# A change to a kernel

A Trainium2 kernel in Tile. Each change is traced through the code before it is run; then its result is given, and at the end why.

## The inputs

From the reference program:

~~~python
D_MODEL = 1024
BATCH = 1
SEQ = 512
DEPTH = 2
N_A = DEPTH // 2
N_B = DEPTH - N_A
N_VRES = max(N_A - 1, 0)
HEAD_DIM = 64
N_HEADS = D_MODEL // HEAD_DIM
D_FF = 4 * D_MODEL
DECAY_LORA = 64
AAA_LORA = 64
MV_LORA = 32
GATE_LORA = 160
Q_BLOCK = 128
N_MOD = 6
NORM_EPS = 1e-6
GN_EPS = 64e-5
L2_EPS = 1e-12
CTX_LEN = 256
GRID_W = 64
N_MIXERS = 2
EXPAND = 2
D_INNER = EXPAND * D_MODEL
MLSTM_HEADS = 4
MLSTM_HEAD_DIM = D_INNER // MLSTM_HEADS
CHUNK = 64
CONV_K = 3
FOURIER_GROUPS = 8
FOURIER_GROUP_DIM = D_INNER // FOURIER_GROUPS
N_MLSTM_LAYERS = (DEPTH + 1) // 2
N_FOURIER_LAYERS = DEPTH // 2
LAST_MLSTM = ((DEPTH - 1) // N_MIXERS) * N_MIXERS
EPS = 1e-6
H = MLSTM_HEADS
DH = MLSTM_HEAD_DIM
_drawn_inputs = setup_inputs
def setup_inputs(seed=0):
    out = dict(first_inputs(seed))
    for name, value in second_inputs(seed + 1).items():
        if name != "x":
            out[name + "_2"] = value
    return out
def setup_inputs(seed=0):
    import zlib
    import numpy as np
    out = dict(_drawn_inputs(seed))
    spreads = {}
    factors = {'rw_w1': 8.0,
     'rw_w2': 8.0,
     'rw_kk': 3.925,
     'rw_ka': 3.745,
     'rw_lnw': 4.175,
     'rw_lnb': 6.234,
     'kv_norm_g': 8.0,
     'kv_mod_b': 8.0,
     'kv_kg': 8.0,
     'fx_qg': 8.0,
     'm_conv_b_2': 2.97,
     'm_b_i_2': 8.0}
    for name, (base, spread) in spreads.items():
        noise = np.random.default_rng([zlib.crc32(name.encode()), seed]).standard_normal(out[name].shape)
        drawn = base * np.exp(spread * noise) if base else spread * noise
        out[name] = __import__('jax').numpy.asarray(drawn.astype(out[name].dtype))
    for name, factor in factors.items():
        out[name] = (out[name] * factor).astype(out[name].dtype)
    return out
~~~

## The kernel

This version passes the check below. Parts that the changes do not touch are left out, as marked.

~~~python
from itertools import chain
from contextlib import ExitStack, contextmanager, nullcontext
import numpy as np
import concourse.bass as bass
import concourse.tile as tile
from concourse import mybir
F32 = mybir.dt.float32
F32R = mybir.dt.float32r
BF16 = mybir.dt.bfloat16
F16 = mybir.dt.float16
U8 = mybir.dt.uint8
AF = mybir.ActivationFunctionType
# ... lines 13 to 18 left out
T = 512
# ... lines 20 to 29 left out
    ident = np.eye(128, dtype=np.float32)
# ... lines 31 to 34 left out
    c128 = np.concatenate([ident, bd, strict, incl, neg_up, neg_up.T], 1)
# ... lines 36 to 50 left out
class Net:
    def __init__(self, tc, st, A):
        self.tc, self.nc, self.A, self.st = tc, tc.nc, A, st
        self.cp = st.enter_context(tc.tile_pool(name="const", bufs=1))
        self.wp = st.enter_context(tc.tile_pool(name="wts", bufs=2))
# ... lines 56 to 63 left out
    def phase(self, name, slots, banks, side=None):
        tc = self.tc
        with ExitStack() as st:
            pool = st.enter_context(tc.tile_pool(name=name, bufs=1, side=side, reuse_waits="tile"))
            mine = [(self.slots, t, (pool, n)) for t, n in slots.items()]
            if banks:
                pp = st.enter_context(tc.tile_pool(name=name + "_ps", bufs=1, space=PSUM, side=side, reuse_waits="tile"))
                mine += [(self.banks, t, (pp, n)) for t, n in banks.items()]
            self.pools.append(pool)
            for where, t, e in mine:
                where.setdefault(t, []).append(e)
            yield
            self.pools.remove(pool)
            for where, t, e in mine:
                where[t].remove(e)
# ... lines 79 to 84 left out
        before = users(self.tabled)
# ... lines 86 to 94 left out
    def slot(self, shape=(128, 512), dt=F32, tag="a"):
        tag = self.alias.get(tag, tag)
        pool, n = self.slots[tag][-1]
        return pool.tile(list(shape), dt, tag=tag, name=tag, bufs=n)
    def fixed(self, shape, dt=F32, name="fix"):
        self._n += 1
        return self.pools[-1].tile(list(shape), dt, name=f"{name}{self._n}", bufs=1)
    def act(self, w, dt=F32):
        return self.slot((128, w), dt, tag="c" if w < 512 and self.slots.get("c") else "a")
    def bank(self, shape=(128, 512), dt=F32, tag="p"):
        pool, n = self.banks[tag][-1]
        return pool.tile(list(shape), dt, tag=tag, name=tag, bufs=n)
    def const(self, shape, dt=F32, name=None):
        self._n += 1
        return self.cp.tile(list(shape), dt, name=f"{name or 'k'}{self._n}")
    def token(self, n):
        return self.cp.tile([128, n], F32, tag="token", name="token", bufs=12)
    def small(self, shape, dt=F32, tag="s", bufs=4):
        pool, n = (self.slots.get(tag) or [(self.pools[-1], bufs)])[-1]
        return pool.tile(list(shape), dt, tag=tag, name=tag, bufs=n)
    def split(self, src, w=512):
        nc = self.nc
        h, l = self.act(w, F32R), self.act(w, F32R)
        nc.scalar.copy(h, src)
        nc.vector.tensor_tensor(l, src, h.bitcast(F32), op=ALU.subtract)
        return h, l
    def split_into(self, h, l, src):
        nc = self.nc
        nc.scalar.copy(h, src)
        nc.vector.tensor_tensor(l, src, h.bitcast(F32), op=ALU.subtract)
        return h, l
    def mm3(self, out, a, b, start, stop):
        mm = self.nc.tensor.matmul
        mm(out, a[0], b[0], start=start, stop=False)
        mm(out, a[0], b[1], start=False, stop=False)
        mm(out, a[1], b[0], start=False, stop=stop)
    def weights(self, src, nk, nn):
        nc = self.nc
        s = self.wp.tile([128, nk, nn], F32, tag="ws", name="ws", bufs=3)
        nc.sync.dma_start(s, src.rearrange("(k p) n -> p k n", p=128))
        h = self.wp.tile([128, nk, nn], F32R, tag="wh", name="wh")
        l = self.wp.tile([128, nk, nn], F32R, tag="wl", name="wl")
        i = nc.scalar.copy(h, s)
        k = nc.vector.tensor_tensor(l, s, h.bitcast(F32), op=ALU.subtract)
        if self.hold:
            self.after(i.ins, self.hold[0].ins.name)
            self.after(k.ins, self.hold[1].ins.name)
            self.hold = None
        return h, l
    def after(self, i, name):
        self.tc.add_manual_dep(i, name, mybir.DependencyInfo(mybir.DependencyClass.NoSync, mybir.DependencyReason.DATA), reason="order")
    def linear_halves(self, pairs, src, cols, evac, steps, whole=False, tags=("p",), w=None):
        nk, (c0, c1) = len(pairs), cols
        nj = (c1 - c0) // 128
        wh, wl = w or self.weights(src[:, c0:c1], nk, c1 - c0)
# ... lines 150 to 164 left out
    def linear(self, groups, src, cols, evac, nn=2048, late=False, then=lambda: None):
        nk = len(groups[0][0])
# ... lines 167 to 178 left out
        for c0 in range(n0, n1, nn):
# ... lines 180 to 183 left out
            for _, w in groups:
                half = None
                for j in range(nj):
                    if w <= 256 and nj <= 2:
                        half = self.bank((128, 2, 256)) if half is None else half
# ... lines 189 to 191 left out
            for k0 in range(0, nk, kstep):
                fetch()
                wh, wl = ahead.pop(0)
                cut = kstep - 2 if c0 == n0 and late else kstep
                for ks in (range(cut), range(cut, kstep)):
                    for j in range(nj):
                        m = min(128, cn - j * 128)
                        sl = slice(j * 128, j * 128 + m)
# ... lines 200 to 207 left out
    def flush(self):
        post, self.post = self.post, []
        for f in post:
            f()
    def linear_tok(self, pairs, src, cols, ntt, evac, between=iter(())):
        nk = len(pairs)
        for c0 in range(cols[0], cols[1], 256):
            wh, wl = self.weights(src[:, c0:c0 + 256], nk, 256)
            for tt in range(ntt):
                p = self.bank((128, 256))
                sl = slice(tt * 128, tt * 128 + 128)
                for k in range(nk):
                    xh, xl = pairs[k]
                    self.mm3(p, (xh[:, sl], xl[:, sl]), (wh[:, k], wl[:, k]), start=(k == 0), stop=(k == nk - 1))
                evac(tt, (c0 - cols[0]) // 256, p)
            next(between, None)
# ... lines 224 to 230 stand in the diff
        self.ones = self.one_row[:, 0:128]
        self.zero8 = self.const([128, 8], name="zero")
        nc.gpsimd.memset(self.zero8, 0.0)
        self.eps = {}
        for n, e in ((1e-6, 1e-6), (64e-5, 64e-5), ("ln", float(10.0 * np.log(2.0)))):
# ... lines 236 to 249 stand in the diff
        nc.vector.tensor_copy(self.lev, lv)
        self.neg16 = self.const([128, 2, 128], BF16, name="neg")
        nc.vector.tensor_copy(self.neg16, c[:, 4:6])
        self.id_bf = self.const([128, 128], BF16, name="idb")
        nc.vector.tensor_copy(self.id_bf, self.ident)
        self.id_h4 = self.const([128, 4, 128], F16, name="idh4")
        nc.vector.tensor_copy(self.id_h4, self.ident.unsqueeze(1).to_broadcast([128, 4, 128]))
        self.id_h = self.id_h4[:, 0]
        self.sel = self.const([32, 40], name="sel")
# ... lines 259 to 263 left out
        self.quads = self.const([128, 32], name="quads")
        nc.vector.tensor_tensor(self.quads, c[:, 0, 0:32], c[:, 0, 32:64], op=ALU.add)
        for k in (64, 96):
# ... lines 267 to 319 stand in the diff
    def PW(self, name, j, n):
        cols = self.pcol[name][j:j + n]
        out, i = [], 0
        while i < n:
            k = i
            while k + 1 < n and cols[k + 1][0] is cols[i][0]:
                k += 1
            out.append((i, k - i + 1, cols[i][0][:, cols[i][1]:cols[k][1] + 1]))
            i = k + 1
        return out
    def silu_cols(self):
        nc = self.nc
        self.ca = {}
# ... lines 333 to 337 left out
    def matvec(self, src, bias, outs):
        nc = self.nc
        acc = [self.slot((128, 1024), tag="ma") for _ in outs]
# ... lines 341 to 343 left out
        for k in range(0, 8, step):
            s = self.slot((128, 1, 1024), tag="mb") if own else self.stage([128, 2, 1024])
            nc.sync.dma_start(s, src[k * 128:(k + step) * 128].rearrange("(k p) n -> p k n", p=128))
            for i in range(step):
                for (cn, _), a in zip(outs, acc):
                    cc = self.ca[cn][:, k + i:k + i + 1]
# ... lines 350 to 358 left out
        for a in acc:
            t = self.slot((128, 1024), tag="mb") if own else self.stage([128, 1024])
            nc.vector.transpose(t, a)
            r = self.small([128, 8, 4], tag="mr", bufs=2)
# ... lines 363 to 365 left out
        for (cn, dst), r in zip(outs, rs):
            p = self.bank((128, 8), tag=self.bgbank)
            for q in range(4):
                nc.tensor.matmul(p[32 * q:32 * q + 32], self.quads, r[:, :, q], start=True, stop=True)
# ... lines 370 to 403 stand in the diff
            outs = []
            for cn, name in names:
                t = self.const([128, 8], name="v")
                outs.append((cn, t))
            yield from self.matvec(src[:, i * 1024:i * 1024 + 1024], (bias, bi * 8), outs)
            for (_, name), (_, t) in zip(names, outs):
                if add:
                    self.add1(t)
                self.vec[name] = t
            yield
# ... lines 414 to 432 left out
        for _ in range(self.bg_on):
# ... lines 434 to 436 left out
        while name not in self.vec:
# ... lines 438 to 453 left out
        nc.scalar.activation(y, x, AF.Ln, scale=ln_scale)
        nc.scalar.activation(y, y, AF.Exp, scale=-0.5, bias=bias)
# ... lines 456 to 490 left out
        nc.scalar.activation(y, p, AF.Ln, scale=1.0 / 1024, bias=self.eps[1e-6])
        nc.vector.tensor_scalar(x, p, 1.0 / 1024, 1e-6, op0=ALU.mult, op1=ALU.add)
        nc.scalar.activation(y, y, AF.Exp, scale=-0.5)
# ... lines 494 to 497 left out
        R = self.ss[0][:, 2]
# ... lines 499 to 505 left out
    def rstd_of(self, p, n):
        nc = self.nc
        x, r, t = (self.token(p.shape[-1]) for _ in range(3))
        nc.scalar.activation(r, p, AF.Ln, scale=1.0 / n, bias=self.eps[1e-6])
        nc.vector.tensor_scalar(x, p, 1.0 / n, 1e-6, op0=ALU.mult, op1=ALU.add)
        nc.scalar.activation(r, r, AF.Exp, scale=-0.5)
        self.newton(r, x, t)
        return r
    def spread(self, r, w=512, tag="p"):
        return self.over_ones(self.diag(r, w), w, tag)
    def diag(self, r, w):
        ntt = w // 128
# ... lines 518 to 523 left out
        R = self.bank((128, w), tag=tag)
        self.nc.tensor.matmul(R, self.ones, dg, start=True, stop=True)
        return R
    def rstd(self, xs, w=512):
        nc = self.nc
        n = len(xs)
        ntt = w // 128
        acc = None
        for k, x in enumerate(xs):
            sq = self.act(w)
            nc.scalar.activation(sq, x, AF.Square)
            if acc is None:
                acc = sq
            else:
                a2 = self.act(w)
                (nc.vector if k >= n - 2 else nc.gpsimd).tensor_tensor(a2, acc, sq, op=ALU.add)
                acc = a2
        p = self.bank((128, ntt))
        for tt in range(ntt):
            nc.tensor.matmul(p[:, tt:tt + 1], acc[:, tt * 128:tt * 128 + 128], self.ones[:, 0:1], start=True, stop=True)
        return self.spread(self.rstd_of(p, 128 * n), w)
    def add_to(self, xs, j, p, gt, norm=True, hf=None):
# ... lines 546 to 551 left out
    def add_linear(self, xs, gt, pairs, src, tags=("p",)):
        nk = len(pairs)
# ... lines 554 to 557 left out
        self.linear_halves(pairs, src, (n, 1024), lambda j, hf, p: self.add_to(xs, n // 128 + j, p, gt, True, hf),
                           self.first_half((1, 0, 4) if nk == 8 else (1, 1, 0)), tags=tags, w=w[0])
    def modulated(self, pairs, xs, R, A, sh, ts=slice(0, 512)):
        nc = self.nc
        us = {}
        for j in range(len(xs) + 2):
            if j < len(xs):
                u = us[j] = self.act(ts.stop - ts.start)
                nc.vector.scalar_tensor_tensor(u, xs[j][:, ts], A[:, j:j + 1], R, op0=ALU.mult, op1=ALU.mult)
            j -= 2
            if j >= 0:
                h, l = (t[:, ts] for t in pairs[j])
# ... lines 570 to 592 stand in the diff
            o = self.wp.tile([128, 1024], F32, tag="ws", name="ws", bufs=3)
            for half in range(2):
                p = self.bank()
                for q in range(4):
                    nc.tensor.transpose(p[:, q * 128:q * 128 + 128], xs[half * 4 + q][:, tt * 128:tt * 128 + 128], self.ident)
                (nc.scalar.copy if half else nc.vector.tensor_copy)(o[:, half * 512:half * 512 + 512], p)
            nc.sync.dma_start(dst[tt * 128:(tt + 1) * 128], o)
    def mlp(self, xs, A, sh, gt, up, down, last, hook):
        nc = self.nc
        hs = [(self.slot(dt=F32R), self.slot(dt=F32R)) for _ in range(8)]
        steps = self.second_half(lambda R, ts: self.modulated(hs, xs, R, A, sh, ts))
        for q in range(4):
# ... lines 605 to 621 left out
            else:
                self.linear([(hid, 512)], src, (0, 1024), lambda j, pp: self.add_to(xs, j, pp[0], gt, q == 3 and last), late=True)
    def dram(self, shape, name):
        return self.dr.tile(list(shape), F32, name=name)
    def reload(self, ap, shape=(128, 512)):
        t = self.slot(shape)
        self.nc.sync.dma_start(t, ap)
        return t
    def save(self, ap, t):
# ... lines 631 to 722 stand in the diff
            cs = self.slot(tag="h")
            nc.vector.tensor_tensor_scan(cs, self.seg, sg, 0.0, op0=ALU.mult, op1=ALU.add)
            cs4 = cs.rearrange("p (c h t) -> p c h t", c=4, h=2)
            mid = self.small([128, 4], tag="mid", bufs=8)
            nc.gpsimd.tensor_copy(mid, cs4[:, :, 0, 63])
# ... lines 728 to 734 stand in the diff
        with self.table():
            for c0 in range(0, 8, 2):
                ks = {}
                cols = (c0 * 128, c0 * 128 + 256)
                def ev_k(j, pp):
                    a, cs, mid = rate[c0 + j], cum[c0 + j], mids[c0 + j]
                    j += c0
                    s1, k = self.slot(), self.slot()
                    nc.scalar.activation(s1, pp[0], AF.Square, scale=self.P("rw_kk", j))
                    nc.scalar.copy(k, pp[0])
                    ex = self.slot((128, 4, 129), tag="ex")
# ... lines 746 to 762 left out
                    nc.vector.scalar_tensor_tensor(s1, k, self.P("rw_kk", j), y, op0=ALU.mult, op1=ALU.mult)
# ... lines 764 to 787 left out
        nc, d, src = self.nc, self.rwd, self.A["rw_wo"][0]
# ... lines 789 to 798 left out
        def evac(c0, pp):
            for q in range(2):
                self.add_to(xs, c0 // 128 + q, pp[q], gt)
        early = []
        for c0 in (0, 256):
# ... lines 804 to 808 left out
        for _, w, pp in early:
            products(w, pp, [6])
        for _ in tail:
            pass
        ys[7] = self.split(self.y7)
        for c0, w, pp in early:
# ... lines 815 to 888 left out
        for n, src in zip(("bt", "kt"), t["src"]):
# ... lines 890 to 898 left out
        mm = nc.tensor.matmul
# ... lines 900 to 910 left out
        mm(p, self.bd, rk, start=True, stop=True)
# ... lines 912 to 929 left out
        mm(p, self.bd, ys, start=True, stop=True)
        y0 = self.slot(tag="f")
        nc.vector.scalar_tensor_tensor(y0, p, -1.0 / 64, ys, op0=ALU.mult, op1=ALU.add)
        sq = self.slot(tag="f")
# ... lines 934 to 936 left out
        mm(p, self.bd, sq, start=True, stop=True)
        rs = sq
        nc.scalar.activation(rs, p, AF.Ln, scale=1.0 / 64, bias=self.eps[64e-5])
        nc.scalar.activation(rs, rs, AF.Exp, scale=-0.5)
        yield
        nc.vector.scalar_tensor_tensor(y0, y0, self.P("rw_lnw", j), rs, op0=ALU.mult, op1=ALU.mult)
        nc.vector.scalar_tensor_tensor(y0, y0, self.P("rw_lnb", j), vf, op0=ALU.add, op1=ALU.add)
# ... lines 944 to 950 left out
        mm = nc.tensor.matmul
        ar = t["ar"][q]
        v, bt, kt, gsc, GT, Hs, QT, yl = (t[n] for n in ("v", "bt", "kt", "gsc", "GT", "Hs", "QT", "yl"))
        def bank(shape, dt=F32):
            return self.bank(shape, dt, tag="q")
        cs = slice(2 * q, 2 * q + 2)
        Bm, Km = self.slot((128, 2, 2, 2, 128), tag=f"B{st}"), self.slot((128, 2, 2, 2, 128), tag="K")
        for src, mat in zip(t["src"], (Bm, Km)):
# ... lines 959 to 968 left out
        rhs, low = self.slot((128, 2, 2, 128), tag=f"x{st}"), self.slot((128, 2, 2, 128), F32R, tag=f"x{st}")
# ... lines 970 to 1002 left out
        nc.vector.tensor_tensor(f(low), f(rhs), f(p1), op=ALU.add)
# ... lines 1004 to 1029 left out
        mm = nc.tensor.matmul
        Z = self.Z[st]
        if st in self.fresh:
# ... lines 1033 to 1104 left out
        nc, A, d = self.nc, self.A, self.fd
# ... lines 1106 to 1144 left out
        def ev_v(tt, c, p):
            t = self.slot((128, 256))
            (nc.scalar.copy if tt % 2 else nc.vector.tensor_copy)(t, p)
            self.save(d["fv"][tt, :, c * 256:c * 256 + 256], t)
# ... lines 1149 to 1153 left out
    def fox_attend(self, hm, out):
        nc, d = self.nc, self.fd
        mm = nc.tensor.matmul
# ... lines 1157 to 1171 left out
        def weights(j):
            s = self.stage([128, 8, 128])
            nc.sync.dma_start(s, self.A["fx_wqg"][0][:, 1024 + j * 128:1152 + j * 128].rearrange("(k p) n -> p k n", p=128))
            h, l = (self.wp.tile([128, 8, 128], F32R, tag=t, name=t) for t in ("wh", "wl"))
            nc.scalar.copy(h, s)
            nc.gpsimd.tensor_tensor(l, s, h.bitcast(F32), op=ALU.subtract)
            gates[j] = h, l, self.bank(tag="g")
# ... lines 1179 to 1189 left out
        def scores(h):
# ... lines 1191 to 1203 left out
            P = heads[h] = self.slot((128, 1280), tag="P")
# ... lines 1205 to 1228 left out
        def turn(h):
            P = heads[h]
# ... lines 1231 to 1239 left out
        def mix(h):
            j, e = h // 2, h % 2
            r = slice(64 * e, 64 * e + 64)
            vh, vl = pairs[j][3:]
            th, tl = heads.pop(h)
            op = self.bank(tag="o")
            for sb in range(4):
                c = slice(rev[sb], rev[sb + 1])
                for i, (a, b) in enumerate(((vh, th), (vh, tl), (vl, th))):
                    mm(op[0:64, sb * 128:], a[:, sb, r], b[:, c], start=(sb == 0 and i == 0), stop=(sb == 3 and i == 2))
            nc.vector.scalar_tensor_tensor(out[j][r], gates[j][r], 1.0, op[0:64], op0=ALU.add, op1=ALU.mult)
# ... lines 1251 to 1274 left out
        xs, acc = [], None
# ... lines 1276 to 1299 left out
        R = self.over_ones(dg, 256)
# ... lines 1301 to 1306 left out
        r1 = self.rstd_of(self.sums(), 1024)
        p = self.sums(which=1)
        x, r2, t, r12 = (self.token(4) for _ in range(4))
        nc.vector.tensor_tensor(x, r1, r1, op=ALU.mult)
        nc.vector.scalar_tensor_tensor(x, p, 1.0 / 1024, x, op0=ALU.mult, op1=ALU.mult)
        nc.scalar.activation(r2, x, AF.Ln, bias=self.eps[1e-6])
        nc.vector.tensor_scalar(x, x, 1e-6, None, op0=ALU.add)
        nc.scalar.activation(r2, r2, AF.Exp, scale=-0.5)
        self.newton(r2, x, t)
        nc.vector.tensor_tensor(r12, r1, r2, op=ALU.mult)
# ... lines 1317 to 1350 left out
        nc, A = self.nc, self.A
# ... lines 1352 to 1355 left out
        src = A["m_w_in_2"][0]
        w = [self.weights(src[:, c:c + 256], 8, 256) for c in (0, 256)]
        pc = [self.bank((128, 2, 256)) for _ in range(2)]
# ... lines 1359 to 1420 left out
                    nc.vector.scalar_tensor_tensor(xs[j], xs[j], self.P("final_g", j), R, op0=ALU.mult, op1=ALU.mult)
# ... lines 1422 to 1434 left out
        nc, A = self.nc, self.A
# ... lines 1436 to 1446 left out
        mm = self.nc.tensor.matmul
# ... lines 1448 to 1454 left out
        nc, A, d = self.nc, self.A, self.md
        mm = nc.tensor.matmul
        ks = 512.0 ** -0.5
# ... lines 1458 to 1515 left out
            nc.vector.scalar_tensor_tensor(u, u, self.P("m_ln_w_2", f), z, op0=ALU.mult, op1=ALU.mult)
            nc.vector.scalar_tensor_tensor(v, v, self.P("m_skip_2", f), z, op0=ALU.mult, op1=ALU.mult)
# ... lines 1518 to 1521 left out
        nc, A = self.nc, self.A
        mm = nc.tensor.matmul
# ... lines 1524 to 1537 left out
        nc.scalar.activation(u, u, AF.Exp, scale=-1.0)
        nc.scalar.activation(u, u, AF.Ln, bias=1.0)
# ... lines 1540 to 1744 left out
    def fourier(self, xs, mA, msh, gt):
# ... lines 1746 to 1748 left out
        with self.phase("fo", {"z": 5}, {}):
# ... lines 1750 to 1790 left out
            with self.phase("fb", {"u": 4, "b": 2, "f": 2, "y": 12}, {"p": 8}):
                self.sstag = "z"
                for half in range(4):
                    ys = []
                    for g in (2 * half, 2 * half + 1):
# ... lines 1796 to 1802 left out
                        for k in range(2):
                            a, b = self.bank((128, 258)), self.bank((128, 256))
                            for o, c0, n0, n1 in ((a, 0, 0, 258), (b, 256, 256, 512)):
                                ks = slice(c0 + k * 128, c0 + k * 128 + 128)
# ... lines 1807 to 1823 left out
    def residual(self):
        cm = self.tc.tile_pool(name="res", bufs=1, reuse_waits="tile")
# ... lines 1826 to 1831 left out
    def layer_mlp(self, xs, l, upto, last=True, hook=lambda: None):
        with self.phase("mlp", {"a": 51 if l == 0 else 46}, {"p": 8}):
            with self.table():
                self.mlp(xs, self.gain(f"norm_mlp_g{l}", self.need(f"sc2{l}")), self.need(f"sh2{l}"), self.need(f"gt2{l}"),
                         self.A["mlp_up"][l], self.A["mlp_down"][l], last, hook)
                if last == "twice":
                    r = self.stats_twice()
            self.settle(upto)
        return r if last == "twice" else None
    def run(self):
        nc, A = self.nc, self.A
        self.bg, self.vec = self.vectors(), {}
# ... lines 1844 to 1872 stand in the diff
                tail = self.rwkv_core()
            xs, cm = self.residual()
            for j in range(8):
                self.save(xs[j], xd[j])
            with self.phase("f2", {"a": 24}, {"p": 7}):
# ... lines 1878 to 1880 left out
        with self.phase("bg", {"ma": 2, "mb": 2, "mr": 2}, {}, "right"):
            self.bg_on, self.bg_upto, self.bg_wait = 3, "gt21", 3
            self.layer_mlp(xs, 0, "gt21")
        kg, mg = self.gain("kv_norm_g", self.need("kvsc")), self.gain("norm_mix_g1", self.need("sc11"))
# ... lines 1885 to 1888 left out
        def hook():
            self.settle("ag1")
            bg.__exit__(None, None, None)
            mx.__enter__()
            self.gate_weights()
            self.side = self.context(A["ctx_2"][0], self.gain("norm_g_20", v["ascc"]), v["ashc"], hc)
        bg.__enter__()
        self.bg_on, self.bg_upto, self.bg_wait = 3, "ag1", 3
        r1, r12 = self.layer_mlp(xs, 1, "ag1", "twice", hook)
# ... lines 1898 to 1905 left out
        G = self.gain("norm_g_20", v["asc0"])
# ... lines 1907 to 1935 left out
~~~

## The check

Each version is built for the chip and then run in the instruction-level simulator with its race detector on. The run must end, and the outputs must be finite and agree with the reference within bounds. A version can fail by a data race, a semaphore race, a deadlock, NaN or inf, wrong values, a read of memory that it has not written, or a refusal by the build. The simulator fills memory that was never written with NaN and refuses most reads of bytes that still belong to an earlier tile. Tile gives a tile its slot at its first write; tiles of one tag take their slots in the order in which the code first writes them, while other ready work may be reordered; a deadlock over slots is found when the kernel is built.

## Change 1, to the kernel above

~~~diff
--- before.py
+++ after.py
@@ -224,7 +224,8 @@
     def setup(self):
         nc, A = self.nc, self.A
         c = self.c128 = self.const([128, 6, 128], name="c128")
-        nc.sync.dma_start(c, A["k_c128"].rearrange("p (a b) -> p a b", b=128))
+        flat = c.rearrange("p a b -> p (a b)")
+        nc.sync.dma_start(flat[:, 0:128], A["k_c128"][:, 0:128])
         self.ident, self.bd, self.tri = c[:, 0], c[:, 1], c[:, 2:4]
         self.one_row = self.const([128, 768], name="ones")
         nc.gpsimd.memset(self.one_row, 1.0)
@@ -236,14 +237,14 @@
             t = self.eps[n] = self.const([128, 1], name="eps")
             nc.gpsimd.memset(t, e)
         self.pcol = {}
-        self.params(("c", "c_2", "c_ctx_2", "norm_mix_g0", "mod_b0"))
-    def late_setup(self):
+    def late_constants(self):
         nc, A, c = self.nc, self.A, self.c128
-        mus = tuple(f"mu{i}" for i in range(6))
-        self.params(mus + ("rw_a0", "rw_w0", "rw_kk", "rw_ka", "rw_rk", "rw_lnw", "rw_lnb"))
+        nc.sync.dma_start(c.rearrange("p a b -> p (a b)")[:, 128:], A["k_c128"][:, 128:])
         self.seg = self.fixed([128, 512])
         nc.gpsimd.memset(self.seg, 1.0)
         nc.gpsimd.memset(self.seg.rearrange("p (a b) -> p a b", b=64)[:, :, 0:1], 0.0)
+    def late_setup(self):
+        nc, A, c = self.nc, self.A, self.c128
         lv = self.stage((128, 8, 128))
         nc.sync.dma_start(lv.rearrange("p a b -> p (a b)"), A["k_levels"])
         self.lev = self.const([128, 8, 128], U8, name="lev")
@@ -267,53 +268,48 @@
             nc.vector.tensor_tensor(self.quads, self.quads, c[:, 0, k:k + 32], op=ALU.add)
         self.nid = self.const([8, 8], name="nid")
         nc.vector.tensor_scalar(self.nid, c[:8, 0, 0:8], -1.0, None, op0=ALU.mult)
-        rest = ["norm_mix_g1", "mod_b1", "b_ada_20", "b_ada_21", "kv_mod_b", "norm_mlp_g0", "norm_mlp_g1", "norm_g_20", "norm_g_21",
-                "kv_norm_g", "final_g", "norm_f_2", "kv_kg", "fx_qg", "m_conv_b_2", "m_ln_w_2", "m_skip_2"]
-        self.params(rest + [f"conv{y}{x}" for y in range(3) for x in range(3)])
-    def param_rows(self, n):
-        A = self.A
-        if n.startswith("mu"):
-            ap = A["rw_mu"][0, int(n[2:])]
-        elif n.startswith("conv"):
-            ap = A["m_conv_w_2"][0, int(n[4]), int(n[5]), 0]
-        elif n == "rw_rk":
-            ap = A[n][0].rearrange("h n -> (h n)")
-        elif n in A:
-            ap = A[n][0] if len(A[n].shape) == 2 else A[n]
-        else:
-            ap = A[n[:-1]][int(n[-1])]
-        return ap.rearrange("(a b) -> a b", b=128)
-    def params(self, names):
+    def param_groups(self):
+        def all_of(n, rows, parts):
+            return [(n, 0, rows, parts)]
+        def two(n, k):
+            return all_of(n, 2 * k, [(f"{n}0", k), (f"{n}1", k)])
+        def one(n, k):
+            return all_of(n, k, [(n, k)])
+        conv = [(f"conv{y}{x}", 16) for y in range(3) for x in range(3)]
+        return [
+            one("c", 8) + one("c_2", 8) + one("c_ctx_2", 8) + two("norm_mix_g", 8) + [("mod_b", 0, 48, [("mod_b0", 48)])]
+            + [p for n in ("rw_a0", "rw_w0", "rw_kk", "rw_ka", "rw_rk") for p in one(n, 8)],
+            all_of("rw_mu", 48, [(f"mu{i}", 8) for i in range(6)]) + one("rw_lnw", 8) + one("rw_lnb", 8) + two("b_ada_2", 24) + one("kv_mod_b", 16),
+            [("mod_b", 48, 48, [("mod_b1", 48)])] + two("norm_mlp_g", 8) + two("norm_g_2", 8)
+            + [p for n in ("kv_norm_g", "final_g", "norm_f_2", "kv_kg", "fx_qg") for p in one(n, 8 if n[-2:] != "kg" and n[-2:] != "qg" else 1)],
+            [("m_conv_w_2", 0, 128, conv[:8])],
+            [("m_conv_w_2", 128, 16, conv[8:])] + [p for n in ("m_conv_b_2", "m_ln_w_2", "m_skip_2") for p in one(n, 16)],
+        ]
+    def load_params(self, group, tag="a"):
         nc, A = self.nc, self.A
-        cur, used, dst = None, 0, None
-        def flush():
-            p = self.bank((128, used))
-            nc.tensor.transpose(p, cur[:used], self.ident[:used, :used])
-            nc.vector.tensor_copy(dst[:, :used], p)
-        for name in names:
-            ap = None if name in ("kv_kg", "fx_qg") else self.param_rows(name)
-            n = 1 if ap is None else ap.shape[0]
-            done = 0
-            cols = []
-            while done < n:
-                if cur is None:
-                    cur, used, dst = self.slot((128, 128)), 0, self.const([128, 128], name="pc")
-                m = min(n - done, 128 - used)
-                if ap is None:
-                    for e in range(2):
-                        src = A[name][0] if name == "fx_qg" else A[name]
-                        nc.sync.dma_start(cur[used:used + 1, e * 64:e * 64 + 64], src.rearrange("(a b) -> a b", a=1))
-                else:
-                    nc.sync.dma_start(cur[used:used + m], ap[done:done + m])
-                cols += [(dst, used + q) for q in range(m)]
-                done += m
-                used += m
-                if used == 128:
-                    flush()
-                    cur = None
-            self.pcol[name] = cols
-        if cur is not None:
-            flush()
+        t, r = self.slot((128, 128), tag=tag), 0
+        for n, r0, rows, _ in group:
+            ap = A[n]
+            if n in ("kv_kg", "fx_qg"):
+                ap = ap.rearrange("(a b) -> a b", a=1) if n == "kv_kg" else ap
+                for e in range(2):
+                    nc.sync.dma_start(t[r:r + 1, e * 64:e * 64 + 64], ap)
+            else:
+                names = "abcdef"[:len(ap.shape)]
+                flat = ap if len(names) == 1 else ap.rearrange(" ".join(names) + " -> (" + " ".join(names) + ")")
+                nc.sync.dma_start(t[r:r + rows], flat.rearrange("(r q) -> r q", q=128)[r0:r0 + rows])
+            r += rows
+        return t, r, group
+    def turn_params(self, t, used, group):
+        nc = self.nc
+        p, dst = self.bank((128, used)), self.const([128, 128], name="pc")
+        nc.tensor.transpose(p, t[:used], self.ident[:used, :used])
+        nc.vector.tensor_copy(dst[:, :used], p)
+        r = 0
+        for _, _, _, parts in group:
+            for name, rows in parts:
+                self.pcol[name] = [(dst, r + q) for q in range(rows)]
+                r += rows
     def P(self, name, j=0):
         t, q = self.pcol[name][j]
         return t[:, q:q + 1]
@@ -370,34 +366,48 @@
             for o, m, ap in self.PW(bias[0], bias[1], 8):
                 nc.vector.tensor_tensor(dst[:, o:o + m], p[:, o:o + m], ap, op=ALU.add)
         self.midway = False
-    def first_vectors(self):
+    def first_loads(self, hook):
         nc, A = self.nc, self.A
-        acc = self.slot(), self.slot()
+        w = {}
+        tags = ["m"] * 16 + ["n"] * 8 + ["h"] * 8
+        for k in range(8):
+            for col in (1, 0):
+                for half in range(2):
+                    t = w[k, col, half] = self.slot(tag=tags[len(w)])
+                    c0 = col * 1024 + half * 512
+                    nc.sync.dma_start(t, A["mod_w"][0, k * 128:(k + 1) * 128, c0:c0 + 512])
+            hook(k)
+        return w
+    def first_vectors(self, w, on_pe, spread):
+        nc = self.nc
+        acc = {(col, half): self.slot() for col in (1, 0) for half in range(2)}
         sh, sc = self.const([128, 8], name="v"), self.const([128, 8], name="v")
-        p = self.bank((128, 8))
-        nc.tensor.matmul(p, self.ident, self.zero8, start=True, stop=False)
-        for k in range(0, 8, 2):
-            for col in (0, 1):
-                s = self.stage([128, 2, 1024])
-                nc.sync.dma_start(s, A["mod_w"][0, k * 128:(k + 2) * 128, col * 1024:(col + 1) * 1024].rearrange("(k p) n -> p k n", p=128))
-                for i in range(2):
-                    cc = self.ca["c"][:, k + i:k + i + 1]
-                    if col == 0:
-                        for j in range(8):
-                            nc.tensor.matmul(p[:, j:j + 1], s[:, i, j * 128:j * 128 + 128], cc, start=False, stop=(k + i == 7 and j == 7))
-                        continue
-                    for a, w in zip(acc, (s[:, i, 0:512], s[:, i, 512:1024])):
-                        if k + i == 0:
-                            nc.vector.tensor_scalar(a, w, cc, None, op0=ALU.mult)
-                        else:
-                            nc.vector.scalar_tensor_tensor(a, w, cc, a, op0=ALU.mult, op1=ALU.add)
-        q = self.bank((128, 8))
-        for j in range(8):
-            nc.tensor.matmul(q[:, j:j + 1], acc[j // 4][:, j % 4 * 128:j % 4 * 128 + 128], self.ones[:, 0:1], start=True, stop=True)
-        for ps, dst, b in ((p, sh, 0), (q, sc, 8)):
-            for o, m, ap in self.PW("mod_b0", b, 8):
+        p, q = self.bank((128, 8)), self.bank((128, 8))
+        for ps in (p, q):
+            nc.tensor.matmul(ps, self.ident, self.zero8, start=True, stop=False)
+        begun = set()
+        for k in range(8):
+            cc = self.ca["c"][:, k:k + 1]
+            for col in (1, 0):
+                if col == 0 and k in on_pe:
+                    for j in range(8):
+                        nc.tensor.matmul(p[:, j:j + 1], w[k, 0, j // 4][:, j % 4 * 128:j % 4 * 128 + 128], cc, start=False, stop=False)
+                    continue
+                for half in range(2):
+                    a = acc[col, half]
+                    if (col, half) in begun:
+                        nc.vector.scalar_tensor_tensor(a, w[k, col, half], cc, a, op0=ALU.mult, op1=ALU.add)
+                    else:
+                        nc.vector.tensor_scalar(a, w[k, col, half], cc, None, op0=ALU.mult)
+                        begun.add((col, half))
+            if k == 1:
+                R = spread()
+        for col, ps, dst in ((1, q, sc), (0, p, sh)):
+            for j in range(8):
+                nc.tensor.matmul(ps[:, j:j + 1], acc[col, j // 4][:, j % 4 * 128:j % 4 * 128 + 128], self.ones[:, 0:1], start=False, stop=(j == 7))
+            for o, m, ap in self.PW("mod_b0", col * 8, 8):
                 nc.vector.tensor_tensor(dst[:, o:o + m], ps[:, o:o + m], ap, op=ALU.add)
-        return sc, sh
+        return sc, sh, R
     def vectors(self):
         A = self.A
         def one(src, i, bias, bi, names, add=False):
@@ -570,23 +580,33 @@
                 i = nc.scalar.activation(h, us[j], AF.Identity, bias=sh[:, j:j + 1])
                 k = nc.vector.scalar_tensor_tensor(l, us[j], sh[:, j:j + 1], h.bitcast(F32), op0=ALU.add, op1=ALU.subtract)
         self.latest = i, k
-    def load_tok(self, src, n, tag=None):
-        nc = self.nc
-        ntt = n // 128
+    def load_tok(self, src):
         st = []
-        for a in range(0, ntt, 2):
-            s = self.wp.tile([128, 2, 1024], F32, tag="ws", name="ws", bufs=3)
-            nc.sync.dma_start(s, src[a * 128:(a + 2) * 128].rearrange("(t p) f -> p t f", p=128))
-            st.append(s)
-        xs = []
+        for a in range(0, 4, 2):
+            s = self.stage([128, 2, 1024])
+            for t in range(2):
+                self.nc.sync.dma_start(s[:, t], src[(a + t) * 128:(a + t + 1) * 128])
+            st += [s[:, 0], s[:, 1]]
+        return st
+    def turn_tok(self, st, tag):
+        nc = self.nc
+        xs, sq = [], []
         for j in range(8):
-            p = self.bank((128, n))
-            for tt in range(ntt):
-                nc.tensor.transpose(p[:, tt * 128:tt * 128 + 128], st[tt // 2][:, tt % 2, j * 128:j * 128 + 128], self.ident)
-            x = self.act(n) if tag is None else self.slot((128, n), tag=tag)
+            p = self.bank()
+            for tt in range(4):
+                nc.tensor.transpose(p[:, tt * 128:tt * 128 + 128], st[tt][:, j * 128:j * 128 + 128], self.ident)
+            x = self.slot(tag=tag)
             (nc.vector.tensor_copy if j % 2 else nc.scalar.copy)(x, p)
             xs.append(x)
-        return xs
+            t = self.slot(tag="h")
+            nc.scalar.activation(t, x, AF.Square)
+            sq.append(t)
+        p = self.bank((128, 4))
+        nc.tensor.matmul(p, self.ident, self.zero8[:, :4], start=True, stop=False)
+        for j in range(8):
+            for tt in range(4):
+                nc.tensor.matmul(p[:, tt:tt + 1], sq[j][:, tt * 128:tt * 128 + 128], self.ones[:, 0:1], start=False, stop=(j == 7 and tt == 3))
+        return xs, p
     def store_tok(self, xs, dst, tts):
         nc = self.nc
         for tt in tts:
@@ -631,92 +651,99 @@
         self.nc.sync.dma_start(ap, t)
     def stage(self, shape, dt=F32):
         return self.wp.tile(list(shape), dt, tag="ws", name="ws", bufs=3)
-    def pad_weights(self, pieces, nk, n):
-        nc = self.nc
-        h, l = self.wp.tile([128, nk, n], F32R, tag="wh", name="wh"), self.wp.tile([128, nk, n], F32R, tag="wl", name="wl")
+    def packed(self, pieces, nk, n, rest=None):
+        nc = self.nc
+        h = self.wp.tile([128, nk, n], F32R, tag="wh", name="wh")
         s = self.stage([128, nk, n])
-        nc.gpsimd.memset(s, 0.0)
-        for r0, r1, k0, k1, c0, c1, ap in pieces:
-            nc.sync.dma_start(s[r0:r1, k0:k1, c0:c1], ap)
-        nc.scalar.copy(h, s)
-        nc.vector.tensor_tensor(l, s, h.bitcast(F32), op=ALU.subtract)
+        top = 0
+        for r0, r1, c0, c1, ap in pieces:
+            nc.sync.dma_start(s[r0:r1, :, c0:c1], ap)
+            top = max(top, r1)
+        nc.scalar.copy(h[:top], s[:top])
+        if rest:
+            nc.vector.tensor_tensor(h[rest], s[rest], h[rest].bitcast(F32), op=ALU.subtract)
+            return h
+        l = self.wp.tile([128, nk, n], F32R, tag="wl", name="wl")
+        nc.vector.tensor_tensor(l[:top], s[:top], h[:top].bitcast(F32), op=ALU.subtract)
         return h, l
-    def small_linear(self, pieces, act, evac):
-        wts = [self.pad_weights(p, 1, 1024) for p in pieces]
-        for j in range(8):
-            p = self.bank()
-            for i, (wh, wl) in enumerate(wts):
-                sl = slice(j * 128, j * 128 + 128)
-                self.mm3(p, (wh[:, 0, sl], wl[:, 0, sl]), act[i], start=(i == 0), stop=(i == len(wts) - 1))
-            evac(j, p)
-    def rwkv_front(self, hs, xx):
+    def value_weights(self, c):
+        return self.weights(self.A["rw_wv"][0][:, c * 256:c * 256 + 256], 8, 256)
+    def rwkv_front(self, hs, xx, begin, w0):
         nc, A = self.nc, self.A
         mm = nc.tensor.matmul
         S = (8, 128, 512)
         d = self.rwd = {n: self.dram(S, n) for n in ("ta", "tb", "tk", "tr", "rk", "gg", "yy")}
         d["gs"] = self.dram((8, 128, 4), "gs")
         d["vv"] = self.dram((4, 128, 1024), "vv")
-        def mix1(m, j):
+        def mix1(m, j, tag):
             u = self.slot()
             if j % 2 or m == 3:
                 nc.vector.scalar_tensor_tensor(u, xx[j], self.P(f"mu{m}", j), hs[j], op0=ALU.mult, op1=ALU.add)
             else:
                 nc.scalar.activation(u, xx[j], AF.Copy, scale=self.P(f"mu{m}", j))
                 nc.gpsimd.tensor_tensor(u, u, hs[j], op=ALU.add)
-            return self.split_into(self.slot(dt=F32R, tag="m"), self.slot(dt=F32R, tag="m"), u)
-        def mix(m):
-            return [mix1(m, j) for j in range(8)]
+            h, l = self.slot(dt=F32R, tag=tag), self.slot(dt=F32R, tag=tag)
+            nc.scalar.copy(h, u)
+            return h, l, u
+        def mix(m, tag):
+            out = []
+            for j in range(9):
+                if j:
+                    h, l, u = out[j - 1]
+                    nc.vector.tensor_tensor(l, u, h.bitcast(F32), op=ALU.subtract)
+                if j < 8:
+                    if m == 3:
+                        begin(j)
+                    out.append(mix1(m, j, tag))
+            return [t[:2] for t in out]
         def kp(ap):
             return ap.rearrange("(k p) n -> p k n", p=128)
         def c4(t):
             return t.rearrange("p (c t) -> p c t", c=4)
-        def ev_v(tt, c, p):
-            t = self.slot((128, 256))
-            (nc.scalar.copy if tt % 2 else nc.vector.tensor_copy)(t, p)
-            self.save(d["vv"][tt, :, c * 256:c * 256 + 256], t)
-        out = {}
-        def lora():
-            wh, wl = self.pad_weights([(0, 128, 0, 8, 0, 64, kp(A["rw_w1"][0])), (0, 128, 0, 8, 192, 256, kp(A["rw_a1"][0]))], 8, 256)
-            pl = self.bank()
-            for m in range(2):
-                sl = slice(m * 128, m * 128 + 128)
-                for k in range(8):
-                    self.mm3(pl, (wh[:, k, sl], wl[:, k, sl]), mix1(1 if m == 0 else 4, k), start=(m == 0 and k == 0), stop=(m == 1 and k == 7))
-                if m == 0:
-                    yield
-            la = self.slot()
-            nc.scalar.activation(la[0:64], pl[0:64], AF.Tanh)
-            nc.scalar.copy(la[64:128], pl[64:128])
-            out["la"] = self.split(la)
-            yield
-            wh, wl = self.pad_weights([(0, 128, 0, 8, 0, 160, kp(A["rw_g1"][0]))], 8, 256)
-            ps = [self.bank(), self.bank()]
+        wv = self.value_weights
+        def value(c, w, ps, ks, tts):
+            for k in ks:
+                for tt in tts:
+                    sl = slice(tt * 128, tt * 128 + 128)
+                    self.mm3(ps[tt], (mv[k][0][:, sl], mv[k][1][:, sl]), (w[0][:, k], w[1][:, k]), start=(k == 0), stop=(k == 7))
+            if ks[-1] < 7:
+                return
+            for tt in tts:
+                t = self.slot((128, 256))
+                (nc.scalar.copy if tt % 2 else nc.vector.tensor_copy)(t, ps[tt])
+                self.save(d["vv"][tt, :, c * 256:c * 256 + 256], t)
+        def low(w, xs, cols=slice(0, 128)):
+            p = self.bank()
             for k in range(8):
-                x = mix1(5, k)
-                for j in range(2):
-                    sl = slice(j * 128, j * 128 + 128)
-                    self.mm3(ps[j], (wh[:, k, sl], wl[:, k, sl]), x, start=(k == 0), stop=(k == 7))
-            out["ga"] = []
-            for p in ps:
-                g = self.slot()
-                nc.scalar.activation(g, p, AF.Sigmoid)
-                out["ga"].append(self.split(g))
-            yield
-        self.linear_tok(mix(3), A["rw_wv"][0], (0, 1024), 4, ev_v, lora())
-        la, ga = out["la"], out["ga"]
-        mk, mr = mix(2), mix(0)
+                self.mm3(p[:cols.stop - cols.start], (w[0][:, k, cols], w[1][:, k, cols]), xs[k], start=(k == 0), stop=(k == 7))
+            return p
+        def stacked(t):
+            h = self.slot(dt=F32R)
+            nc.scalar.copy(h, t)
+            r = self.slot(dt=F32R, tag="l")
+            nc.scalar.copy(r[0:64], h[0:64])
+            nc.vector.tensor_tensor(r[64:128], t[64:128], h[64:128].bitcast(F32), op=ALU.subtract)
+            return r
+        def twice(n):
+            return [(0, 128, c, c + 64, kp(A[n][0])) for c in (0, 64)]
+        def second(n):
+            return self.packed([(r, r + 64, 0, 1024, A[n][0].unsqueeze(1)) for r in (0, 64)], 1, 1024)
+        def low2(w, x, evac):
+            for j in range(8):
+                p = self.bank()
+                sl = slice(j * 128, j * 128 + 128)
+                mm(p, w[0][:, 0, sl], x, start=True, stop=False)
+                mm(p, w[1][0:64, 0, sl], x[0:64], start=False, stop=True)
+                evac(j, p)
         def ev_g(j, p):
             g = self.slot()
-            nc.vector.tensor_copy(g, p)
+            (nc.vector.tensor_copy if j % 2 else nc.scalar.copy)(g, p)
             self.save(d["gg"][j], g)
-        self.small_linear([[(0, 128, 0, 1, 0, 1024, A["rw_g2"][0][0:128].unsqueeze(1))],
-                           [(0, 32, 0, 1, 0, 1024, A["rw_g2"][0][128:160].unsqueeze(1))]], ga, ev_g)
         rate, cum, mids = [], [], []
         def ev_a(j, p):
             a = self.slot(tag="h")
             nc.scalar.activation(a, p, AF.Sigmoid, bias=self.P("rw_a0", j))
             rate.append(a)
-        self.small_linear([[(64, 128, 0, 1, 0, 1024, A["rw_a2"][0].unsqueeze(1))]], [la], ev_a)
         def ev_w(j, p):
             sg = self.slot()
             nc.scalar.activation(sg, p, AF.Sigmoid, bias=self.P("rw_w0", j))
@@ -728,7 +755,47 @@
             nc.vector.tensor_tensor(cs4[:, :, 0], cs4[:, :, 0], mid.unsqueeze(2).to_broadcast([128, 4, 64]), op=ALU.subtract)
             cum.append(cs)
             mids.append(mid)
-        self.small_linear([[(0, 64, 0, 1, 0, 1024, A["rw_w2"][0].unsqueeze(1))]], [la], ev_w)
+        ps = [self.bank((128, 256)) for _ in range(4)]
+        mv = mix(3, "m")
+        value(0, w0, ps, range(8), range(4))
+        w1, wa = wv(1), self.packed(twice("rw_w1"), 8, 128)
+        x = mix(1, "n")
+        value(1, w1, [self.bank((128, 256)) for _ in range(4)], range(8), range(4))
+        w2 = wv(2)
+        p = low(wa, x)
+        la = self.slot()
+        nc.scalar.activation(la, p, AF.Tanh)
+        la = stacked(la)
+        wa = self.packed(twice("rw_a1"), 8, 128)
+        x = mix(4, "n")
+        value(2, w2, [self.bank((128, 256)) for _ in range(4)], range(8), range(4))
+        w3 = wv(3)
+        aa = stacked(low(wa, x))
+        wg = self.packed([(0, 128, 0, 160, kp(A["rw_g1"][0]))] + [(0, 128, c, c + 32, kp(A["rw_g1"][0][:, 128:160])) for c in (160, 192)], 8, 224)
+        x = mix(5, "n")
+        value(3, w3, [self.bank((128, 256)) for _ in range(4)], range(8), range(4))
+        ps = low(wg, x), low(wg, x, slice(128, 224))
+        mk, mr = mix(2, "m"), mix(0, "n")
+        for g in self.param_groups()[2:]:
+            self.turn_params(*self.load_params(g))
+        g0, g1 = self.slot(), self.slot()
+        nc.scalar.activation(g0, ps[0], AF.Sigmoid)
+        nc.scalar.activation(g1[:96], ps[1][:96], AF.Sigmoid)
+        g0 = self.split_into(self.slot(dt=F32R, tag="l"), self.slot(dt=F32R, tag="l"), g0)
+        gh = self.slot(dt=F32R, tag="l")
+        nc.scalar.copy(gh[:96], g1[:96])
+        nc.vector.tensor_tensor(gh[32:64], g1[32:64], gh[32:64].bitcast(F32), op=ALU.subtract)
+        low2(second("rw_a2"), aa, ev_a)
+        wa = self.packed([(0, 128, 0, 1024, A["rw_g2"][0][0:128].unsqueeze(1))], 1, 1024)
+        wb = self.packed([(r, r + 32, 0, 1024, A["rw_g2"][0][128:160].unsqueeze(1)) for r in (0, 32, 64)], 1, 1024, slice(64, 96))
+        for j in range(8):
+            p = self.bank()
+            sl = slice(j * 128, j * 128 + 128)
+            self.mm3(p, (wa[0][:, 0, sl], wa[1][:, 0, sl]), g0, start=True, stop=False)
+            mm(p, wb[0:96, 0, sl], gh[0:96], start=False, stop=True)
+            ev_g(j, p)
+        low2(second("rw_w2"), la, ev_w)
+        self.late_setup()
         one_ka = self.small([128, 8], tag="ka", bufs=1)
         for o, n, ap in self.PW("rw_ka", 0, 8):
             nc.vector.tensor_scalar(one_ka[:, o:o + n], ap, -1.0, 1.0, op0=ALU.mult, op1=ALU.add)
@@ -1844,29 +1911,38 @@
         xd = self.dram((8, 128, 512), "xd")
         pre = self.phase("pre", {"src0": 2, "ar0": 2, "v0": 1, "gsc": 4}, {}, "right")
         pre.__enter__()
-        with self.phase("f0", {"a": 12, "m": 32, "h": 16, "ex": 2}, {"p": 8}):
+        with self.phase("f0", {"a": 8, "m": 16, "n": 16, "h": 16, "l": 5, "ex": 2}, {"p": 8}):
             self.setup()
+            groups = self.param_groups()
+            g = self.load_params(groups[0])
+            st = self.load_tok(A["x"][0])
+            self.turn_params(*g)
             self.silu_cols()
-            xs = self.load_tok(A["x"][0], 512, "m")
+            late = []
+            def hook(k):
+                if k == 1:
+                    late.append(self.load_params(groups[1]))
+            w = self.first_loads(hook)
+            w0 = self.value_weights(0)
+            self.late_constants()
+            xs, p = self.turn_tok(st, "n")
+            self.turn_params(*late[0])
+            hs, xx = [], []
             with self.table():
-                R = self.rstd(xs)
-            sc, sh = self.first_vectors()
-            for j in range(8):
-                self.save(xd[j], xs[j])
-            self.late_setup()
+                sc, sh, R = self.first_vectors(w, range(4), lambda: self.spread(self.rstd_of(p, 1024)))
             G = self.gain("norm_mix_g0", sc)
-            hs, xx = [], []
-            for j in range(8):
-                u = self.slot(tag="h")
-                nc.vector.scalar_tensor_tensor(u, xs[j], G[:, j:j + 1], R, op0=ALU.mult, op1=ALU.mult)
-                nc.scalar.activation(u, u, AF.Identity, bias=sh[:, j:j + 1])
-                hs.append(u)
-            for u in hs:
-                e = self.slot(tag="h")
-                nc.gpsimd.tensor_tensor(e[:, 1:], u[:, :511], u[:, 1:], op=ALU.subtract)
-                nc.scalar.activation(e[:, 0:1], u[:, 0:1], AF.Copy, scale=-1.0)
-                xx.append(e)
-            self.rwkv_front(hs, xx)
+            def begin(j):
+                while len(hs) < min(8, j + 3):
+                    j = len(hs)
+                    u, e = self.slot(tag="h"), self.slot(tag="h")
+                    nc.vector.scalar_tensor_tensor(u, xs[j], G[:, j:j + 1], R, op0=ALU.mult, op1=ALU.mult)
+                    nc.scalar.activation(u, u, AF.Identity, bias=sh[:, j:j + 1])
+                    nc.gpsimd.tensor_tensor(e[:, 1:], u[:, :511], u[:, 1:], op=ALU.subtract)
+                    nc.scalar.activation(e[:, 0:1], u[:, 0:1], AF.Copy, scale=-1.0)
+                    hs.append(u)
+                    xx.append(e)
+                    self.save(xd[j], xs[j])
+            self.rwkv_front(hs, xx, begin, w0)
         with self.phase("cend", {"GT": 2, "Hs": 2, "QT": 2, "yl": 2, "f": 4, "m": 3}, {"pf": 1}, "right"):
             with self.phase("bg", {"ma": 1, "mr": 2}, {}, "right"):
                 self.bg_on, self.bg_upto = 1, "gt20"
~~~

### Trace

1. The hunks, in order.
- `setup`: `c128` is loaded in two DMAs, columns 0:128 (`ident`) early and 128: in `late_constants`. `seg` moves there too.
- `params` becomes `param_groups`, `load_params` and `turn_params`: five groups, each one "a" slot, one "p" bank and one `pc` constant.
- `first_loads` puts `mod_w` into 32 slots of tags "m", "n", "h". `first_vectors` uses four "a" accumulators and banks `p`, `q`.
- `load_tok` uses two "ws" tiles. `turn_tok` writes `xs` into "n", squares into "h", and sums them in one bank.
- `packed` replaces `pad_weights` without the memset. `rwkv_front` is rebuilt with `value`, `low`, `stacked`, `low2` and a new tag "l".
- `run`: phase "f0" becomes a 8, m 16, n 16, h 16, l 5, ex 2, with 8 "p" banks.

2. Do the groups fit 128 rows?
- Group 0: 8+8+8+16+48+40 = 128.
- Group 1: 48+8+8+48+16 = 128.
- Group 2: 48+16+16+24+2 = 106.
- Group 3: 128. Group 4: 16+48 = 64.

`mu`, `rw_a0`, `rw_w0` and `rw_ka` are turned before `rwkv_front`, so their names exist at first use. `bd` and `seg` are written in `late_constants`, ahead of `ev_w`.

3. Space. The old phase had 12+32+16 = 60 slots of 2 KiB and the new one has 8+16+16+16+5 = 61, a growth of 2 KiB. The total cannot be formed from the printed lines.

4. Do the early slots cycle?
- `tags` gives k=0..3 to "m", k=4,5 to "n" and k=6,7 to "h".
- "n" holds 8 weights plus 8 `xs`, which is 16. "h" holds 8 weights plus 8 `sq`, also 16.
- - "a" holds groups 0 and 1, four `acc` and the tile that `spread` takes through `diag`, which is 7 of 8.
- "ws" holds two `st` tiles and the stage of `w0`, which is 3 of 3.
- `mix(3, "m")` needs the "m" weights released, and `first_vectors` does that before `G` exists.
- `begin` takes 16 "h" tiles. The weights and `sq` are all read before `sh` exists, so the slots are free.
- `mix(1, "n")` needs `xs` released; `begin` holds their last reads, including `self.save(xd[j], xs[j])`.

None of these waits points backwards.

5. Is accumulation in `first_vectors` right? `on_pe` is `range(4)`. Column 0 for k=0..3 accumulates into `p` after the zero matmul with `start=True` over all 8 columns. At k=4, `(0, half)` is not in `begun`, so `tensor_scalar` starts `acc[0, half]`, and k=5..7 add to it. The ones-matmuls add the partition sums with `start=False`. The Trainium skill, "PSUM — Partial Sum Buffer", says a matmul without the first flag adds where the bit is set, and the zero matmul set the bits of those columns. `turn_tok` uses the same opening with `self.zero8[:, :4]`, and 8 chunks × 128 matches `rstd_of(p, 1024)`.

6. Do "wh" and "wl" (bufs 2) cycle? The order of writes is w0, w1, wa(rw_w1), w2, wa(rw_a1), w3, wg, rw_a2, wa(g2), wb, rw_w2.
- wa(rw_w1) needs w0 freed by `value(0)`, which is earlier.
- w2 needs w1 freed by `value(1)`.
- wa(rw_a1) needs the first `low`; w3 needs `value(2)`; wg needs the second `low`.
- rw_a2 needs w3 freed; wa(g2) needs wg freed by both `low(wg, ...)` calls.
- wb takes only "wh" and needs rw_a2 freed by `low2`.
- rw_w2 needs wa(g2) freed by the gate loop, all traced before it.

Each slot is freed by work written earlier.

7. Tag "l" has 5 slots: `la`, `aa`, the two halves of `g0`, and `gh` make exactly 5. For "h" later, `rate` and `cum` take 16 tiles. `hs` and `xx` are last read in `mix(0, "n")`, which precedes `ev_a`. `mix(0, "n")` needs the "n" tiles of `mix(5)` freed by `low(wg, x, ...)`, which does not wait on it. `mk` needs `mv` freed by `value(3)`. Banks: the two `ps` of the gate stay live across three `turn_params`, 5 of 8 at most.

8. Are unwritten bytes read now that the memset is gone?
- `twice` fills columns 0:128 on all partitions.
- `wg` fills 0:160, 160:192 and 192:224, all 224 columns.
- `second` fills rows 0:64 and 64:128.
- `wb` fills rows 0:96, with `top` = 96, and is read as `wb[0:96]`.
- `low(wg, x, slice(128, 224))` writes `p[:96]`. `g1[:96]` and `gh[:96]` follow it, and `gh[0:96]` is the read.
- `stacked` writes `r[0:64]` and `r[64:128]`.
- `turn_params` reads `t[:used]`, and for `kv_kg` and `fx_qg` both 64-column halves are loaded.

Every read lies inside a write.

9. Is `stacked` with `low2` a three-term product? `x` has the high part in rows 0:64 and the low part in 64:128. `w[0]` has the high weights in both halves, so the first matmul gives wh·xh + wh·xl. The second, `w[1][0:64]` against `x[0:64]`, adds wl·xh, which completes the three terms of `mm3`.

The riskier point is the bank. The Trainium skill, "PSUM — Partial Sum Buffer", warns that TensorE writes from different row tiles into one bank can collide. Here the first matmul spans rows 0:128 and the second rows 0:64. Both start at partition 0 and share array rows, so they are not disjoint tiles running side by side. The same holds for `wb[0:96]` after `mm3`.

10. The gate tail, rank rows 128:160, in three blocks of 32.
- `gh` after the copy is (h, h, h). `gh[32:64] = g1[32:64] - gh[32:64]` makes it (h, l, h).
- `wb` after the copy is (h, h, h), and `rest = slice(64, 96)` makes it (h, h, l).
- The sum is wh·gh + wh·gl + wl·gh.

All three blocks of `g1` hold the same 32 values, because `wg` columns 128:160, 160:192 and 192:224 all come from `rw_g1[:, 128:160]`. Both in-place subtracts overlap exactly, and their two inputs start at the same partition, 32 or 64.

11. Which mix feeds which weight? `mix(1)` goes to `rw_w1` with Tanh, then `rw_w2` and `ev_w`. `mix(4)` goes to `rw_a1`, then `rw_a2` and `ev_a`. `mix(5)` feeds the gate and `mix(3)` the values. This matches the removed `lora`. `stacked(low(wa, x))` reads PSUM from ScalarE and from VectorE with one PSUM input, and Tile orders same-bank accesses.

`begin(0)` builds `hs[0..2]`, `begin(3)` extends to index 5 and `begin(5)` reaches 7, so `xx[j]` exists before each `mix1`.

12. `late_setup` now runs after `low2(..., ev_w)`, so `quads`, `lev` and `sel` are written later. Their printed readers, such as `matvec`, belong to the background vectors. Whether `linear` can start that work earlier is in left-out lines 414 to 438; `bg_on` is first set in print in phase "cend". The "a" tag with 8 slots is also used in `ev_k`, whose body (746 to 762) is left out.

13. Weighing. No printed line gives a slot cycle, an unwritten read or a missing product term. The riskiest new access is `mm(p, wb[0:96, 0, sl], gh[0:96], ...)` on tiles that are no longer zeroed. It is closed by `nc.scalar.copy(h[:top], s[:top])` with `top` = 96 and `nc.scalar.copy(gh[:96], g1[:96])`. The remaining exposure is the 2 KiB of growth, the smaller "a" tag in unseen lines, and the partial-row float32r matmuls. The version is expected to pass.

Verdict before the run: it passes the check (chance of passing: 66 in 100).

### Result

The version passed the check.

## Why change 1 passed

A near version read memory that it had not written, or went out of bounds:

~~~text
RuntimeError: Attempt to read data for sbuf tensor ws_1050 (id: 205) accessed memory that's potentially conflicting with
  - ws_804 (line 133, 
~~~

From that version to this one:

~~~diff
--- before.py
+++ after.py
@@ -772,5 +772,5 @@
         w3 = wv(3)
         aa = stacked(low(wa, x))
-        wg = self.packed([(0, 128, 0, 160, kp(A["rw_g1"][0]))] + [(0, 128, c, c + 32, kp(A["rw_g1"][0][:, 128:160])) for c in (160, 192)], 8, 256)
+        wg = self.packed([(0, 128, 0, 160, kp(A["rw_g1"][0]))] + [(0, 128, c, c + 32, kp(A["rw_g1"][0][:, 128:160])) for c in (160, 192)], 8, 224)
         x = mix(5, "n")
         value(3, w3, [self.bank((128, 256)) for _ in range(4)], range(8), range(4))
~~~

The change replaces `pad_weights` with `packed`, which has no `nc.gpsimd.memset(s, 0.0)`. The rule comes from the code and the check: `nc.scalar.copy(h[:top], s[:top])` reads all `n` columns of the stage tile on rows below `top`, so the pieces must cover that whole range. In the old `pad_weights`, the memset protected the 256-wide tile.

For `wg` the pieces write columns 0:160, 160:192 and 192:224, and `n` is 224, so the copy and the subtract read only loaded bytes. The near version passed 256. Columns 224:256 of each of the 8 `k` rows got no DMA, and the copy read them from a reused "ws" slot. The message matches: a read of `ws_1050` touched memory conflicting with the earlier `ws_804`. It does not name the instruction; the copy in `packed` is likely, being the first reader.

The matmuls take only `slice(0, 128)` and `slice(128, 224)`, so on a chip those stale columns would likely never reach an output (not run). The other `packed` calls are fully covered: `twice` 128 of 128 columns, `second` rows 0:128, `wa` of `rw_g2` rows 0:128, `wb` rows 0:96.

The trace in hindsight. The forecast was right. Step 8 decided it: "`wg` fills 0:160, 160:192 and 192:224, all 224 columns" is the very line that separates this version from the failing one. One sentence of step 11 is false: `begin` sets `j = len(hs)` inside its `while`, so the bound `min(8, j + 3)` moves with it, and `begin(0)` alone builds all eight of `hs` and `xx`. Its conclusion, that `xx[j]` exists before each `mix1`, still holds. Step 13 ranked `wb[0:96]` as the riskiest access, while the near version broke at the width of `wg`. Steps 3 and 12 rested on left-out lines; the pass settles space, the 8-slot "a" tag and the later `late_setup` for the check. Step 9's argument about row tiles in one bank was an inference; the pass settles nothing about it on the chip (not run).

To carry over. When a memset is removed from a staging tile that several DMAs fill in pieces, compare the union of the pieces' rows and columns with the range that the next copy reads, not only with what the matmuls use.
